# A change to a kernel

A Trainium2 kernel in raw Bass. Each change is traced through the code before it is run; then its result is given, and at the end why.

## The inputs

From the reference program:

~~~python
D_MODEL = 1024
BATCH = 1
SEQ = 256
DEPTH = 2
GRID_W = 64
ROPE_THETA = 10000.0
Q_BLOCK = 128
EPS = 1e-6
PLE_DIM = 256
MLA_HEADS = 8
MLA_Q_LORA = 256
MLA_KV_LORA = 128
MLA_NOPE = 64
MLA_ROPE = 32
MLA_V = 64
GLA_HEADS = 4
GLA_DK = 64
GLA_DV = 128
GLA_GATE_RANK = 16
GLA_GATE_NORM = 16.0
GLA_CHUNK = 64
GQA_HEADS = 16
GQA_KV_HEADS = 4
GQA_HEAD_DIM = 64
N_EXPERTS = 16
EC_CAPACITY_FACTOR = 2
EXPERT_FF = 1024
D_MIX = MLA_HEADS * MLA_V + GLA_HEADS * GLA_DV
EVEN_SPLITS = (MLA_Q_LORA, MLA_KV_LORA, MLA_ROPE,
               GLA_HEADS * GLA_DK, GLA_HEADS * GLA_DK, GLA_HEADS * GLA_DV,
               2 * GLA_GATE_RANK, GLA_HEADS * GLA_DV)
ODD_SPLITS = (GQA_HEADS * GQA_HEAD_DIM, GQA_KV_HEADS * GQA_HEAD_DIM, GQA_KV_HEADS * GQA_HEAD_DIM)
N_EVEN = (DEPTH + 1) // 2
N_ODD = DEPTH // 2
DEEPNORM_ALPHA = (2.0 * DEPTH) ** 0.25
DEEPNORM_BETA = (8.0 * DEPTH) ** -0.25
HEAD_DIM = 64
RET_HEADS = (3 * D_MODEL // 8) // HEAD_DIM
RET_CHUNK = 256
MOBA_TOPK = 3
def setup_inputs(seed=0):
    out = dict(first_inputs(seed))
    for name, value in second_inputs(seed + 1).items():
        if name != "x":
            out[name + "_2"] = value
    return out
def setup_inputs(seed=0):
    import zlib
    import numpy as np
    out = dict(_drawn_inputs(seed))
    spreads = {}
    factors = {'mla_q_norm': 8.0,
     'mla_kv_norm': 8.0,
     'gla_gate_w_fwd': 3.378,
     'gla_gate_b_fwd': 6.922,
     'gla_gate_w_bwd': 3.218,
     'gla_gate_b_bwd': 6.989,
     'gla_norm': 8.0,
     'gqa_q_norm': 8.0,
     'gqa_k_norm': 8.0,
     'ple_gate_b': 8.0,
     'ffn1_norm_2': 3.975,
     'conv_b_2': 2.946,
     'conv_ln_g_2': 28.35,
     'conv_ln_b_2': 26.001,
     'ffn2_norm_2': 5.069,
     'final_norm_2': 7.46,
     'mix_norm_2': 3.729}
    for name, (base, spread) in spreads.items():
        noise = np.random.default_rng([zlib.crc32(name.encode()), seed]).standard_normal(out[name].shape)
        drawn = base * np.exp(spread * noise) if base else spread * noise
        out[name] = __import__('jax').numpy.asarray(drawn.astype(out[name].dtype))
    for name, factor in factors.items():
        out[name] = (out[name] * factor).astype(out[name].dtype)
    return out
~~~

## The kernel

This version passes the check below. Parts that the changes do not touch are left out, as marked.

~~~python
import concourse.bass as bass
import concourse.mybir as mybir
import numpy as np
from concourse.alu_op_type import AluOpType as ALU
F32 = mybir.dt.float32
BF16 = mybir.dt.bfloat16
I32 = mybir.dt.int32
F32R = mybir.dt.float32r
ACT = mybir.ActivationFunctionType
AX = mybir.AxisListType.X
P = 128
SEQ = 256
TILES = SEQ // P
D = 1024
DC = D // P
DEPTH = 2
EPS = 1e-6
ALPHA = (2.0 * DEPTH) ** 0.25
BANK = 512
Q_LORA, KV_LORA, ROPE_A = 256, 128, 32
MLA_HEADS, NOPE, V_DIM = 8, 64, 64
# ... lines 22 to 27 stand in the diff
O_KPE = O_CKV + KV_LORA
O_GQ = O_KPE + ROPE_A
O_GK = O_GQ + GLA_HEADS * DK
O_GV = O_GK + GLA_HEADS * DK
O_LR = O_GV + GLA_HEADS * DV
O_GR = O_LR + 2 * RANK
EVEN_IN = O_GR + GLA_HEADS * DV
GQA_HEADS, KV_HEADS, HD = 16, 4, 64
# ... lines 36 to 41 left out
RW, MW = RET_HEADS * HD, MOBA_HEADS * HD
# ... lines 43 to 51 left out
    half = rot_dim // 2
# ... lines 53 to 57 left out
    same = (m // CHUNK) == (l // CHUNK)
# ... lines 59 to 78 left out
class Signal:
    def __init__(self, nc, name):
        self.sem = nc.alloc_semaphore(name)
        self.base = 0
    def at(self, n):
        return self.base + n
    def advance(self, n):
        self.base += n
class Chain:
    def __init__(self, nc, name):
        self.sem = nc.alloc_semaphore(name)
        self.steps = 0
    def link(self, engine, instruction):
        self.steps += 1
        instruction.then_inc(self.sem, 1)
        engine.wait_ge(self.sem, self.steps)
class WeightStream:
# ... lines 96 to 102 left out
    def add(self, loads, index, n_loads=1):
# ... lines 104 to 107 left out
    def take(self, n):
        self.taken += n
        return self.taken - n
# ... lines 111 to 125 left out
def plan_weights(nc, stream, t):
    def matrix(w, n, leading=0):
        widths = [min(BANK, n - n0) for n0 in range(0, n, BANK)]
        for i, width in enumerate(widths):
# ... lines 130 to 156 left out
    def ffn(which, layer):
# ... lines 158 to 162 left out
        def down(slot, f0):
# ... lines 164 to 183 left out
def build_program(nc, t, out):
# ... lines 185 to 191 left out
    x_cols = sb("x_cols", DC, SEQ)
    mix_cols = sb("mix_cols", DC, SEQ)
    ln_params = sb("ln_params", 2, D)
    ident = sb("ident", P)
    chunk_masks = sb("chunk_masks", 4, P)
# ... lines 197 to 200 left out
    ones_row = sb("ones_row", P)
# ... lines 202 to 206 left out
    arena_size = 18296
# ... lines 208 to 226 left out
    ps = nc.alloc_psum_tensor("psum", [P, 8, BANK], F32)
    signals = {}
    def signal(name):
        if name not in signals:
            signals[name] = Signal(nc, name)
        return signals[name]
    dve_chain, act_chain, pool_chain = (Chain(nc, n) for n in ("dve_chain", "act_chain", "pool_chain"))
# ... lines 234 to 240 left out
        def __init__(self, at=0):
            self.at = at
        def take(self, *dims):
            n = int(np.prod(dims))
            assert self.at + n <= arena_size, (self.at, n)
            flat = arena[:, self.at:self.at + n]
            self.at += n
            if len(dims) == 1:
                return flat
            names = "abcd"[:len(dims)]
            spec = f"p ({' '.join(names)}) -> p {' '.join(names)}"
            return flat.rearrange(spec, **dict(zip(names[1:], dims[1:])))
    def load_params(sp, *pairs):
        for dst, src in pairs:
            sp.dma_start(dst, src, allow_slow_non_contiguous=True).then_inc(params.sem, 16)
            params_count[0] += 16
    def setup_ready(engine):
        engine.wait_ge(setup_loaded.sem, 32)
    def params_ready(engine):
        engine.wait_ge(params.sem, params_count[0])
    def spread(row):
        return row.partition_broadcast(P) if len(row.shape) == 1 else row.broadcast_to([P, row.shape[-1]])
# ... lines 263 to 280 left out
        def _(pool):
            pool.memset(ones_row[:, :], 1.0)
            pool.memset(zeros_bf[:, :], 0.0)
            pool.memset(half_power[:, :], -0.5)
    def column_steps(src, high, low, gain=None, src_ready=()):
        turned, kept = signal("columns_turned"), signal("columns_high_kept")
# ... lines 287 to 296 left out
        def keep_high(act):
            if gain is not None:
                params_ready(act)
            for b in range(DC // 2):
# ... lines 301 to 303 left out
                else:
                    for c in (2 * b, 2 * b + 1):
                        last = act.activation(high[:, c, :], ps[:, b, c % 2 * SEQ:c % 2 * SEQ + SEQ], ACT.Copy,
                                              scale=gain[:, c:c + 1])
# ... lines 308 to 327 left out
            def _(sp):
                load_params(sp, *first_params)
                stream.issue(sp)
                load_params(sp, *more_params)
            @block.tensor
            def _(pe):
                turn(pe)
            @block.scalar
            def _(act):
                keep_high(act)
                ahead.first_high(act)
            @block.vector
            def _(dve):
                keep_low(dve)
                ahead.first_low(dve)
# ... lines 343 to 374 left out
        def products(self, pe, i, only=None):
# ... lines 376 to 405 left out
        return PartedProducts(stream.taken, n, x_hi, x_lo, banks, freed=signal("projection_kept"))
# ... lines 407 to 413 left out
            def _(sp):
                stream.issue(sp)
            @block.tensor
            def _(pe):
                for k in range(2 * units):
                    job.products(pe, k // 2, k % 2)
                    extra.get("tensor", nothing)(pe, k)
# ... lines 421 to 442 left out
            def _(dve):
                for k in range(2 * units):
                    if k > 1:
                        job.part_low(dve, k // 2, k % 2)
                    extra.get("vector", nothing)(dve, k)
            if "gpsimd" in extra:
                @block.gpsimd
                def _(pool):
                    extra["gpsimd"](pool)
# ... lines 452 to 457 left out
    def rotate(engine, first, second, cos, sin, scratch, chain=dve_chain):
# ... lines 459 to 488 left out
    def layer_norm_centre(act, y, stats, got, centred):
        act.wait_ge(got.sem, got.at(1))
        act.activation(y[:, 1, :], y[:, 1, :], ACT.Identity, scale=stats[:, 1, 14:15],
                       bias=stats[:, 1, 15:16]).then_inc(centred.sem, 1)
    def mix_products(job):
# ... lines 494 to 496 left out
        def dve_side(dve):
            for k in range(4):
                if k < 2:
                    chunks = slice(4 * k, 4 * k + 4)
                    dve_chain.link(dve, dve.tensor_copy(x_hi[:, chunks, :], mix_cols[:, chunks, :]))
                    dve.tensor_tensor(mix_lo[:, chunks, :], mix_cols[:, chunks, :], x_hi[:, chunks, :].bitcast(F32),
                                      ALU.subtract).then_inc(job.x_made.sem, 1)
# ... lines 504 to 513 left out
            def _(sp):
                stream.issue(sp)
            @block.tensor
            def _(pe):
                job.products(pe, 0), job.products(pe, 1)
            @block.scalar
            def _(act):
                act_side(act)
                layer_norm_centre(act, y, stats, got, centred)
# ... lines 523 to 538 left out
            def _(pool):
                layer_norm_root(pool, stats, wanted, got)
        job.close()
        job.x_made.advance(2), wanted.advance(1), got.advance(1), centred.advance(1)
    def attention(heads, q_of, k_of, v_of, mix_head, scale, masked, mem):
        deep = 4
        scores, norm, turned, kept, summed, stored = (signal(s) for s in (
# ... lines 546 to 552 left out
        with nc.Block() as block:
            @block.sync
            def _(sp):
                stream.issue(sp)
            @block.tensor
            def _(pe):
# ... lines 559 to 565 left out
                def turn(h):
# ... lines 567 to 573 left out
                    last.then_inc(turned.sem, 1)
# ... lines 575 to 592 left out
            def _(dve):
                def peaks(h):
                    dve.wait_ge(scores.sem, scores.at(h + 1))
                    src = ps[:, h % deep, :].rearrange("p (a k) -> p a k", a=TILES)
                    if masked:
                        if h >= deep:
                            dve.wait_ge(turned.sem, turned.at(h - deep + 1))
# ... lines 600 to 625 left out
            def _(act):
                def exps(h):
                    act.wait_ge(peak.sem, peak.at(h + 1))
                    if h >= deep:
                        act.wait_ge(turned.sem, turned.at(h - deep + 1))
                    for a in range(TILES):
                        src = e_buf[:, h % deep, a, 0:keys(a)] if masked else ps[:, h % deep, a * SEQ:(a + 1) * SEQ]
                        act.activation(e_buf[:, h % deep, a, 0:keys(a)], src, ACT.Exp,
                                       bias=small[:, h % deep, a, 1:2], scale=scale,
                                       accum_out=small[:, h % deep, a, 2:3]).then_inc(expd.sem, 1)
                def keep(h):
                    act.wait_ge(turned.sem, turned.at(h + 1))
# ... lines 638 to 646 left out
                def store(h):
                    act.wait_ge(summed.sem, summed.at(h + 1))
                    act.copy(mix_cols[:, (mix_head + h) // 2, :], ps[:, 6 + h // 2 % 2, 0:SEQ]).then_inc(stored.sem, 1)
# ... lines 650 to 660 left out
    def even_mixer():
        mem = Arena()
# ... lines 663 to 669 left out
        base = mem.at
        q = mem.take(TILES, MLA_HEADS, MLA_QK)
        kv = mem.take(TILES, MLA_HEADS, NOPE + V_DIM)
        k = mem.take(TILES, MLA_HEADS, MLA_QK)
# ... lines 674 to 679 stand in the diff
        sums = stat[:, 0:4]
        roots = stat[:, 4:8]
        unit = stream.take(1)
# ... lines 683 to 691 stand in the diff
                for a in range(TILES):
                    act.activation(latent[:, a, 0:Q_LORA], h[:, a, O_CQ:O_CQ + Q_LORA], ACT.Square,
                                   accum_out=sums[:, a:a + 1])
# ... lines 695 to 697 left out
                act.wait_ge(rooted.sem, rooted.at(1))
                act.wait_ge(squared.sem, squared.at(1))
                for a in range(TILES):
                    act.activation(latent[:, a, 0:Q_LORA], h[:, a, O_CQ:O_CQ + Q_LORA], ACT.Copy,
                                   scale=roots[:, a:a + 1])
                    last = act.activation(latent[:, a, Q_LORA:], h[:, a, O_CKV:O_CKV + KV_LORA], ACT.Copy,
                                          scale=roots[:, 2 + a:3 + a])
                last.then_inc(scaled.sem, 1)
                params_ready(act)
                for c in range(3):
                    act.wait_ge(turned.sem, turned.at(c + 1))
# ... lines 709 to 714 stand in the diff
                    else:
                        act.wait_ge(stream.used, unit + 1)
                    width = MLA_HEADS * MLA_QK // 2
                    for i in range(2):
                        act.copy(q[:, a, 4 * i:4 * i + 4, :],
                                 ps[:, 4 * a + i, 0:width].rearrange("p (h d) -> p h d", d=MLA_QK))
# ... lines 721 to 724 left out
                for g in range(MLA_HEADS):
                    act.wait_ge(turned.sem, turned.at(3 + g + 1))
                    dst = (q_cols if g < 4 else k_cols)[0:MLA_QK, 2 * (g % 4):2 * (g % 4) + 2, :]
# ... lines 728 to 744 stand in the diff
                uq = w[:, 0:2 * MLA_HEADS * MLA_QK].rearrange("p (c n) -> p c n", c=2)
# ... lines 746 to 751 stand in the diff
                                      uq[:, c, i * width:(i + 1) * width], start=c == 0, stop=c == 1)
                    for i in range(2):
                        last = pe.matmul(ps[:, 4 * a + 2 + i, :], latent_cols[:, 2, a * P:(a + 1) * P],
# ... lines 755 to 757 left out
                for g in range(MLA_HEADS):
                    src = q if g < 4 else k
                    for i in range(4):
                        hd, a = 2 * (g % 4) + i // 2, i % 2
                        last = pe.transpose(ps[0:MLA_QK, g, i * P:(i + 1) * P], src[:, a, hd, :], ident[:, :])
                    last.then_inc(turned.sem, 1)
            @block.vector
            def _(dve):
# ... lines 766 to 776 stand in the diff
                for a in range(TILES):
                    wide = [scratch[:, i, 0:MLA_HEADS * half].rearrange("p (h f) -> p h f", h=MLA_HEADS)
                            for i in range(4)]
                    cos, sin = (rope_mla[:, a, i:i + 1, :].broadcast_to([P, MLA_HEADS, half]) for i in range(2))
                    last = rotate(dve, q[:, a, :, NOPE:NOPE + half], q[:, a, :, NOPE + half:], cos, sin, wide)
                    if a == 0:
                        dve_chain.link(dve, last)
# ... lines 784 to 802 stand in the diff
        qk_cols = mem.take(2, pairs, SEQ)
# ... lines 804 to 833 stand in the diff
            def _(sp):
# ... lines 835 to 877 stand in the diff
                            for a in range(TILES):
                                last = pe.matmul(ps[:, 2 * d + hh, (2 * pr + a) * P:(2 * pr + a + 1) * P],
# ... lines 880 to 886 stand in the diff
                        bank = 4 + 2 * a + hh
                        cols = slice(pr * DV, (pr + 1) * DV)
# ... lines 889 to 899 left out
                last.then_inc(outs.sem, 1)
                pe.wait_ge(normed.sem, normed.at(1))
                for c in range(GLA_HEADS):
                    for a in range(TILES):
                        last = pe.transpose(ps[:, c // 2, c % 2 * SEQ + a * P:c % 2 * SEQ + (a + 1) * P],
                                            o[:, a, c * P:(c + 1) * P], ident[:, :])
                last.then_inc(mixed.sem, 1)
            @block.scalar
# ... lines 908 to 927 stand in the diff
                last.then_inc(exps.sem, 1)
# ... lines 929 to 935 stand in the diff
                act.wait_ge(mixed.sem, mixed.at(1))
                for c in range(0, GLA_HEADS, 2):
                    act.copy(mix_cols[:, 4 + c:6 + c, :], ps[:, c // 2, :].rearrange("p (c q) -> p c q", c=2))
            @block.gpsimd
            def _(pool):
                pool.wait_ge(squares.sem, squares.at(1))
                inverse_root(pool, roots, sums, DV).then_inc(rooted.sem, 1)
            @block.vector
            def _(dve):
                params_ready(dve)
                dve.wait_ge(silus.sem, silus.at(1))
                for a in range(TILES):
# ... lines 948 to 967 stand in the diff
                    for d in range(2):
                        n = order[d][step]
                        nxt, end = (n + 1, (n + 1) * CHUNK - 1) if d == 0 else (n - 1, n * CHUNK)
                        for pr in range(pairs):
                            update = ps[:, 2 * d + pr + 4 * (n % 2), n // 2 * DV:n // 2 * DV + DV]
                            if step == 0:
                                last = dve.tensor_copy(state[:, d, pr, nxt, :], update)
                            else:
                                last = dve.scalar_tensor_tensor(
                                    out=state[:, d, pr, nxt, :], in0=state[:, d, pr, n, :],
                                    scalar=up[:, d, pr, end:end + 1], in1=update, op0=ALU.mult, op1=ALU.add)
# ... lines 979 to 989 stand in the diff
                        cols = slice(hd * DV, (hd + 1) * DV)
                        last = dve.scalar_tensor_tensor(
                            out=o[:, a, cols], in0=ps[:, 4 + 2 * a + hd % 2, hd // 2 * DV:hd // 2 * DV + DV],
# ... lines 993 to 999 stand in the diff
    def odd_mixer():
        mem = Arena()
# ... lines 1002 to 1014 left out
        squares = mem.take(TILES * most * HD)
# ... lines 1016 to 1018 left out
        squared, summed, rooted, doubled, turned = (signal(s) for s in (
# ... lines 1020 to 1032 left out
        def sum_heads(dve, g):
            n = TILES * group_heads[g]
            dve.wait_ge(squared.sem, squared.at(g + 1))
            dve.tensor_reduce(stat_of(g, 0), squares[:, 0:n * HD].rearrange("p (h d) -> p h d", d=HD), AX,
                              ALU.add).then_inc(summed.sem, 1)
        def root_heads(pool, g):
            pool.wait_ge(summed.sem, summed.at(g + 1))
            inverse_root(pool, stat_of(g, 64), stat_of(g, 0), HD).then_inc(rooted.sem, 1)
        def rotate_heads(dve, g):
# ... lines 1042 to 1044 left out
            gain = gains[:, which:which + 1, :].rearrange("p (u v) d -> p u v d", u=1)
            dve.wait_ge(rooted.sem, rooted.at(g + 1))
# ... lines 1047 to 1069 left out
        with nc.Block() as block:
            @block.sync
            def _(sp):
                stream.issue(sp)
            @block.scalar
            def _(act):
                square_heads(act, 2)
                for b in range((GQA_HEADS // 2 + KV_HEADS) // 2):
                    act.wait_ge(turned.sem, turned.at(b + 1))
                    dst = q_cols[:, 2 * b:2 * b + 2, :] if b < GQA_HEADS // 4 else \
                        k_cols[:, 2 * b - GQA_HEADS // 2:2 * b - GQA_HEADS // 2 + 2, :]
                    act.copy(dst, ps[:, b, :].rearrange("p (c q) -> p c q", c=2))
            @block.vector
            def _(dve):
                sum_heads(dve, 2)
                rotate_heads(dve, 2)
                for a in range(TILES):
                    last = dve.tensor_copy(k_twice[:, a], heads_of(2, h)[:, a].rearrange("p h (u d) -> p h u d", u=1)
                                           .broadcast_to([P, KV_HEADS, 2, HD]))
                last.then_inc(doubled.sem, 1)
            @block.gpsimd
            def _(pool):
                root_heads(pool, 2)
            @block.tensor
            def _(pe):
                for b in range((GQA_HEADS // 2 + KV_HEADS) // 2):
# ... lines 1096 to 1103 left out
                    last.then_inc(turned.sem, 1)
# ... lines 1105 to 1109 left out
        half = lambda i: slice(i % 2 * HD, i % 2 * HD + HD)
# ... lines 1111 to 1147 left out
    def experts(layer):
        mem = Arena()
# ... lines 1150 to 1173 left out
        bias = Arena(loop_end - D).take(D)
# ... lines 1175 to 1180 left out
        class first_parts:
            @staticmethod
            def first_high(act):
                act.wait_ge(routers_loaded.sem, 16 * DEPTH)
                act.copy(router_hi[:, :, :], router).then_inc(router_high.sem, 1)
# ... lines 1186 to 1199 left out
        logits, affs, turned, ranked, turned_back, hot, gathered, kept, four, spread_s = (signal(s) for s in (
# ... lines 1201 to 1210 left out
            def _(sp):
                stream.issue(sp)
# ... lines 1213 to 1362 left out
            def _(pool):
                pool.memset(ones, 1.0).then_inc(ones_made.sem, 1)
# ... lines 1365 to 1380 left out
            def _(sp):
                if tables:
                    tables.load(sp)
                with sp.Fori(0, EXPERTS - 1) as e:
                    for k in range(6):
                        sp.wait_ge(used, e * 6 + (first + k + 1))
                        stream.load(sp, first + k, e + 1)
                stream.issued = first + 6 * EXPERTS
                stream.issue(sp)
# ... lines 1390 to 1452 left out
            def _(pool):
                with pool.Fori(0, EXPERTS) as e:
                    pool.wait_ge(used, e * 6 + (first - 2))
                    pool.tensor_copy(tokens_now.rearrange("p c (u s) -> p c u s", u=1),
                                     picked_cols[:, :, bass.ds(e, 1), :]).then_inc(token_set.sem, 1)
                    pool.wait_ge(used, e * 6 + (first + 1))
                    pool.tensor_copy(back_now.rearrange("p (u q) -> p u q", u=1),
                                     spread_back[:, bass.ds(e, 1), :]).then_inc(back_set.sem, 1)
# ... lines 1461 to 1468 left out
            def _(sp):
                stream.issue(sp)
# ... lines 1471 to 1484 left out
            def _(act):
                layer_norm_centre(act, rest, stats, got, centred)
            @block.gpsimd
            def _(pool):
                layer_norm_root(pool, stats, wanted, got)
# ... lines 1490 to 1493 left out
        squares, rooted = signal("squares_summed"), signal("root_ready")
        scaled = [signal(f"tile_{a}_scaled") for a in range(TILES)]
# ... lines 1496 to 1498 left out
            def _(sp):
                load_params(sp, (norm_cols[:, :], gain_row.rearrange("(c p) -> p c", p=P)), *more_params)
                stream.issue(sp)
            @block.tensor
            def _(pe):
                turn(pe)
            @block.scalar
            def _(act):
                for a in range(TILES):
                    last = act.activation(normed[:, a, :], x[:, a, :], ACT.Square, accum_out=sums[:, a:a + 1])
                last.then_inc(squares.sem, 1)
                ahead.first_high(act)
                act.wait_ge(rooted.sem, rooted.at(1))
                act.activation(normed[:, 0, :], x[:, 0, :], ACT.Copy, scale=roots[:, 0:1]).then_inc(scaled[0].sem, 1)
                keep_high(act)
            @block.vector
            def _(dve):
                ahead.first_low(dve)
                dve.wait_ge(rooted.sem, rooted.at(1))
                dve.tensor_scalar(normed[:, 1, :], x[:, 1, :], roots[:, 1:2], None,
                                  ALU.mult).then_inc(scaled[1].sem, 1)
                keep_low(dve)
            @block.gpsimd
            def _(pool):
                pool.wait_ge(squares.sem, squares.at(1))
                inverse_root(pool, roots, sums, D).then_inc(rooted.sem, 1)
# ... lines 1525 to 1527 left out
        mem = Arena(13312)
# ... lines 1529 to 1688 left out
    def second_mixer(layer):
        mem = Arena()
# ... lines 1691 to 1699 left out
        qk_cols = mem.take(4 * RW // P, SEQ)
        after = mem.at
# ... lines 1702 to 1768 left out
        turned, rotated_ret, rotated_moba = (signal(s) for s in (
            "columns_turned", "retention_heads_rotated", "block_heads_rotated"))
        means, centre_ready, sq, variances, rooted, scaled = (signal(s) for s in (
            "means_ready", "centred_ready", "squares_made", "variances_ready", "root_ready", "tokens_scaled"))
        with nc.Block() as block:
            @block.sync
            def _(sp):
                load_params(sp, (decay, t["c_decay"].rearrange("h a p q -> p h a q")))
                stream.issue(sp)
# ... lines 1778 to 1784 left out
            def _(act):
# ... lines 1786 to 1788 left out
                act.activation(root, ps[:, 7, :].rearrange("p (c q) -> p c q", c=2), ACT.Sqrt,
                               bias=EPS).then_inc(rooted.sem, 1)
                for g in range(n_chunks // 2):
                    act.wait_ge(turned.sem, turned.at(g + 1))
                    act.copy(qk_cols[:, 2 * g:2 * g + 2, :], ps[:, g, :].rearrange("p (c q) -> p c q", c=2))
                params_ready(act)
                act.wait_ge(scaled.sem, scaled.at(1))
                for c in range(2):
                    act.activation(mix_cols[:, 2 * RW // P + c, :], centred[:, c, :], ACT.Silu,
                                   scale=conv_norm[:, 0, c:c + 1], bias=conv_norm[:, 1, c:c + 1])
            @block.vector
            def _(dve):
                dve.wait_ge(means.sem, means.at(1))
                dve.tensor_tensor(centred, acc, ps[:, 6, :].rearrange("p (c q) -> p c q", c=2),
                                  ALU.subtract).then_inc(centre_ready.sem, 1)
# ... lines 1804 to 1808 left out
                dve.wait_ge(rooted.sem, rooted.at(1))
                dve.wait_ge(centre_ready.sem, centre_ready.at(1))
                dve_chain.link(dve, dve.reciprocal(root, root))
                dve.tensor_tensor(centred, centred, root, ALU.mult).then_inc(scaled.sem, 1)
            @block.gpsimd
            def _(pool):
                for a in range(TILES):
                    last = rotate_heads(pool, pool_chain, a, o_mq, moba_scratch[:, a], ROT_RET, ROT_MOBA)
                last.then_inc(rotated_moba.sem, 1)
            @block.tensor
            def _(pe):
# ... lines 1820 to 1824 left out
                for g in range(n_chunks // 2):
# ... lines 1826 to 1834 left out
                    last.then_inc(turned.sem, 1)
# ... lines 1836 to 1838 left out
        mem = Arena(after)
        s_buf = mem.take(2, TILES, SEQ)
        y = mem.take(TILES, RW)
        squares = mem.take(TILES, RW)
        sums, roots = stat[:, 0:TILES * RET_HEADS], stat[:, 16:16 + TILES * RET_HEADS]
        scores, decayed, outs, squared, summed, rooted, normed, mixed = (signal(s) for s in (
# ... lines 1845 to 1847 left out
        with nc.Block() as block:
            @block.sync
            def _(sp):
                stream.issue(sp)
            @block.tensor
            def _(pe):
# ... lines 1854 to 1862 left out
                def sum_values(h):
# ... lines 1864 to 1868 left out
                    last.then_inc(outs.sem, 1)
# ... lines 1870 to 1881 left out
            def _(dve):
                params_ready(dve)
                for h in range(RET_HEADS):
                    dve.wait_ge(scores.sem, scores.at(h + 1))
                    if h >= 2:
                        dve.wait_ge(outs.sem, outs.at(h - 1))
# ... lines 1888 to 1892 left out
                dve.tensor_reduce(sums.rearrange("p (a h) -> p a h", a=TILES),
                                  squares.rearrange("p a (h d) -> p a h d", d=HD), AX, ALU.add).then_inc(summed.sem, 1)
                dve.wait_ge(rooted.sem, rooted.at(1))
# ... lines 1896 to 1903 left out
            def _(act):
                act.wait_ge(outs.sem, outs.at(RET_HEADS))
                act.activation(squares, ps[:, 4:4 + TILES, 0:RW], ACT.Square).then_inc(squared.sem, 1)
                act.wait_ge(mixed.sem, mixed.at(1))
                act.copy(mix_cols[:, 0:2, :], ps[:, 2, :].rearrange("p (c q) -> p c q", c=2))
                act.copy(mix_cols[:, 2, :], ps[:, 3, 0:SEQ])
            @block.gpsimd
            def _(pool):
                pool.wait_ge(summed.sem, summed.at(1))
                inverse_root(pool, roots, sums, HD).then_inc(rooted.sem, 1)
        scores.advance(RET_HEADS), decayed.advance(RET_HEADS), outs.advance(RET_HEADS)
        squared.advance(1), summed.advance(1), rooted.advance(1), normed.advance(1), mixed.advance(1)
        half = lambda i: slice(i % 2 * HD, i % 2 * HD + HD)
# ... lines 1917 to 1923 left out
            def _(sp):
                stream.issue(sp)
            @block.tensor
            def _(pe):
                job.products(pe, 0), job.products(pe, 1)
            @block.scalar
            def _(act):
                act_side(act)
            @block.vector
            def _(dve):
                dve_side(dve)
                for h in range(2):
                    job.wait(dve, h)
                    for a in range(TILES):
                        cols = slice(h * BANK, (h + 1) * BANK)
                        dve.tensor_tensor(x[:, a, cols], x[:, a, cols], ps[:, 2 * h + a, :], ALU.add)
        job.close()
        job.x_made.advance(2)
    def final_norm():
        normed = Arena().take(TILES, D)
        sums, roots = stat[:, 0:TILES], stat[:, TILES:2 * TILES]
        squares, rooted, done, stored = (signal(s) for s in ("squares_summed", "root_ready", "tokens_scaled",
                                                            "output_stored"))
        with nc.Block() as block:
            @block.sync
            def _(sp):
                load_params(sp, (ln_params[:, 0, :], spread(t["final_norm_2"])))
                for a in range(TILES):
                    sp.wait_ge(done.sem, done.at(a + 1))
                    sp.dma_start(out[0, a * P:(a + 1) * P, :], normed[:, a, :]).then_inc(stored.sem, 16)
                sp.wait_ge(stored.sem, 16 * TILES)
            @block.scalar
            def _(act):
                for a in range(TILES):
                    last = act.activation(normed[:, a, :], x[:, a, :], ACT.Square, accum_out=sums[:, a:a + 1])
                last.then_inc(squares.sem, 1)
            @block.gpsimd
            def _(pool):
                pool.wait_ge(squares.sem, squares.at(1))
                inverse_root(pool, roots, sums, D).then_inc(rooted.sem, 1)
            @block.vector
            def _(dve):
                params_ready(dve)
                dve.wait_ge(rooted.sem, rooted.at(1))
# ... lines 1968 to 1975 stand in the diff
    mix_out_norm()
    experts(1)
    for layer in range(DEPTH):
# ... lines 1979 to 2000 left out
~~~

## The check

Each version is built for the chip and then run in the instruction-level simulator with its race detector on. The run must end, and the outputs must be finite and agree with the reference within bounds. A version can fail by a data race, a semaphore race, a deadlock, NaN or inf, wrong values, a read of memory that it has not written, or a refusal by the build. The simulator fills memory that was never written with NaN and refuses most reads of bytes that still belong to an earlier tile. The race detector takes semaphore waits and drains, with what follows from them, as order. Queue order serves between TensorE's matmuls and transposes, except in the row-tile case below; on another engine it does not order a compute instruction's write after an earlier compute instruction's read, whatever the distance. It also counts as data races, when nothing orders them, two engines on one PSUM bank and 32-partition quadrant, reads included; two matmuls from different row tiles of one tiling mode into one bank and quadrant; and two Pool instructions in which different Q7 cores both read or both write the same 16 partitions, the cores being counted from each operand's start partition. A wait on an engine's compute instruction covers its earlier compute instructions. Most reads of SBUF or PSUM bytes last written under another tensor's name are refused, padding included.

## Change 1, to the kernel above

~~~diff
--- before.py
+++ after.py
@@ -22,6 +22,7 @@
 MLA_QK = NOPE + ROPE_A
 GLA_HEADS, DK, DV, RANK, CHUNK = 4, 64, 128, 16, 64
 N_CHUNKS = SEQ // CHUNK
+GLA_WIDTH = GLA_HEADS * DK
 GATE_NORM = 16.0
 O_CQ = 0
 O_CKV = O_CQ + Q_LORA
@@ -674,6 +675,12 @@
         q_cols = mem.take(MLA_HEADS, SEQ)
         k_cols = mem.take(MLA_HEADS, SEQ)
         mem_att = mem.at
+        gla_mem = Arena(arena_size - 2000)
+        gate_w = gla_mem.take(2 * GLA_WIDTH)
+        gla_gain = gla_mem.take(DV)
+        lr_cols = gla_mem.take(SEQ)
+        log_a = gla_mem.take(TILES, 2 * GLA_WIDTH)
+        soft = x_cols[:, 0:TILES * 2, :].rearrange("p (a c) q -> p a (c q)", a=TILES)
         latent = mem.take(TILES, Q_LORA + KV_LORA)
         latent_cols = mem.take(3, SEQ)
         scratch = mem.take(4, TILES * MLA_HEADS * ROPE_A // 2)
@@ -683,9 +690,18 @@
         squared, rooted, scaled, turned, taken, ready, kept, k_made, qk_made, freed = (signal(s) for s in (
             "squares_summed", "root_ready", "latents_scaled", "columns_turned", "latents_turned", "up_projected",
             "up_kept", "k_heads_ready", "qk_heads_ready", "head_columns_kept"))
+        cleared, lr_turned, lr_kept, gate_logits, logits_taken, soft_made = (signal(s) for s in (
+            "gate_weights_cleared", "gate_inputs_turned", "gate_inputs_kept", "gate_logits", "gate_logits_taken",
+            "soft_parts"))
         with nc.Block() as block:
             @block.sync
             def _(sp):
+                sp.wait_ge(cleared.sem, cleared.at(1))
+                load_params(sp, (gate_w[0:RANK, 0:GLA_WIDTH], t["gla_gate_w_fwd"][0]),
+                            (gate_w[RANK:2 * RANK, GLA_WIDTH:], t["gla_gate_w_bwd"][0]),
+                            (gate_w[2 * RANK:2 * RANK + 1, 0:GLA_WIDTH], t["gla_gate_b_fwd"]),
+                            (gate_w[2 * RANK:2 * RANK + 1, GLA_WIDTH:], t["gla_gate_b_bwd"]),
+                            (gla_gain, spread(t["gla_norm"][0])))
                 stream.issue(sp)
             @block.scalar
             def _(act):
@@ -709,6 +725,9 @@
                     last = act.activation(latent_cols[:, c, :], ps[:, c, 0:SEQ], ACT.Copy,
                                           scale=norm_cols[:, c:c + 1])
                 last.then_inc(taken.sem, 1)
+                act.wait_ge(logits_taken.sem, logits_taken.at(1))
+                act_chain.link(act, act.activation(soft, soft, ACT.Exp, scale=-1.0))
+                act.activation(soft, soft, ACT.Ln, bias=1.0).then_inc(soft_made.sem, 1)
                 for a in range(TILES):
                     if a == 0:
                         act.wait_ge(ready.sem, ready.at(1))
@@ -728,17 +747,30 @@
                     act.copy(dst, ps[0:MLA_QK, g, :].rearrange("p (h q) -> p h q", h=2))
             @block.gpsimd
             def _(pool):
+                pool.memset(gate_w, 0.0).then_inc(cleared.sem, 1)
+                pool.wait_ge(cleared.sem, cleared.at(1))
+                pool.memset(lr_cols[2 * RANK:2 * RANK + 1, :], 1.0)
                 pool.wait_ge(squared.sem, squared.at(1))
                 inverse_root(pool, roots[:, 0:2], sums[:, 0:2], Q_LORA)
                 inverse_root(pool, roots[:, 2:4], sums[:, 2:4], KV_LORA).then_inc(rooted.sem, 1)
             @block.tensor
             def _(pe):
+                for a in range(TILES):
+                    last = pe.transpose(ps[0:2 * RANK, 7, a * P:(a + 1) * P], h[:, a, O_LR:O_LR + 2 * RANK],
+                                        ident[:, :])
+                last.then_inc(lr_turned.sem, 1)
                 pe.wait_ge(scaled.sem, scaled.at(1))
                 for c in range(3):
                     for a in range(TILES):
                         last = pe.transpose(ps[:, c, a * P:(a + 1) * P], latent[:, a, c * P:(c + 1) * P],
                                             ident[:, :])
                     last.then_inc(turned.sem, 1)
+                params_ready(pe)
+                pe.wait_ge(lr_kept.sem, lr_kept.at(1))
+                for a in range(TILES):
+                    last = pe.matmul(ps[:, 5 + a, :], lr_cols[0:2 * RANK + 1, a * P:(a + 1) * P],
+                                     gate_w[0:2 * RANK + 1, :], start=True, stop=True)
+                last.then_inc(gate_logits.sem, 1)
                 pe.wait_ge(taken.sem, taken.at(1))
                 stream.wait(pe, unit)
                 w = stream.slot(unit)
@@ -746,6 +778,8 @@
                 ukv = w[:, 2 * MLA_HEADS * MLA_QK:2 * MLA_HEADS * MLA_QK + D]
                 width = MLA_HEADS * MLA_QK // 2
                 for a in range(TILES):
+                    if a == 1:
+                        pe.wait_ge(logits_taken.sem, logits_taken.at(1))
                     for i in range(2):
                         for c in range(2):
                             pe.matmul(ps[:, 4 * a + i, 0:width], latent_cols[:, c, a * P:(a + 1) * P],
@@ -766,11 +800,20 @@
                 half = ROPE_A // 2
                 kpe = h[:, :, O_KPE:O_KPE + ROPE_A]
                 small = [scratch[:, i, 0:TILES * half].rearrange("p (a f) -> p a f", a=TILES) for i in range(4)]
+                dve.wait_ge(lr_turned.sem, lr_turned.at(1))
+                dve.tensor_copy(lr_cols[0:2 * RANK, :], ps[0:2 * RANK, 7, 0:SEQ]).then_inc(lr_kept.sem, 1)
                 dve_chain.link(dve, rotate(dve, kpe[:, :, 0:half], kpe[:, :, half:], rope_mla[:, :, 0, :],
                                            rope_mla[:, :, 1, :], small))
                 for a in range(TILES):
                     dve.tensor_copy(k[:, a, :, NOPE:], kpe[:, a, :].rearrange("p (u r) -> p u r", u=1)
                                     .broadcast_to([P, MLA_HEADS, ROPE_A]))
+                dve.wait_ge(gate_logits.sem, gate_logits.at(1))
+                logits = ps[:, 5:5 + TILES, :]
+                dve_chain.link(dve, dve.tensor_scalar(log_a, logits, 0.0, None, ALU.min))
+                dve.scalar_tensor_tensor(out=soft, in0=log_a, scalar=-2.0, in1=logits, op0=ALU.mult,
+                                         op1=ALU.add).then_inc(logits_taken.sem, 1)
+                dve.wait_ge(soft_made.sem, soft_made.at(1))
+                dve.tensor_tensor(log_a, log_a, soft, ALU.subtract)
                 dve.wait_ge(kept.sem, kept.at(TILES))
                 for a in range(TILES):
                     dve.tensor_copy(k[:, a, :, 0:NOPE], kv[:, a, :, 0:NOPE])
@@ -784,19 +827,14 @@
                 last.then_inc(qk_made.sem, 1)
         squared.advance(1), rooted.advance(1), scaled.advance(1), turned.advance(3 + MLA_HEADS)
         taken.advance(1), ready.advance(1), kept.advance(TILES), qk_made.advance(1)
+        for s in (cleared, lr_turned, lr_kept, gate_logits, logits_taken, soft_made):
+            s.advance(1)
         attention(MLA_HEADS, lambda i: q_cols[0:MLA_QK, i, :], lambda i: k_cols[0:MLA_QK, i, :],
                   lambda i, b: kv[:, b, i, NOPE:], 0, MLA_QK ** -0.5, False, Arena(mem_att))
-        return h, base
-    def gla(h, base):
+        return h, base, log_a, gla_gain
+    def gla(h, base, log_a, gain):
         mem = Arena(base)
-        width = GLA_HEADS * DK
-        pairs = GLA_HEADS // 2
-        gate_w = mem.take(2 * width)
-        gate_b = mem.take(2 * width)
-        gain = mem.take(DV)
-        lr_cols = mem.take(SEQ)
-        log_a = mem.take(TILES, 2 * width)
-        soft = mem.take(TILES, 2 * width)
+        width, pairs = GLA_WIDTH, GLA_HEADS // 2
         up = mem.take(2, pairs, SEQ)
         down = mem.take(2, pairs, SEQ)
         tail = mem.take(TILES, 2, width)
@@ -804,30 +842,17 @@
         q_up = mem.take(2, pairs, SEQ)
         state = mem.take(2, pairs, N_CHUNKS, DV)
         o = mem.take(TILES, GLA_HEADS * DV)
+        scrap = mem.take(DV)
         gate = mem.take(TILES, GLA_HEADS * DV)
         att = x_cols[:, :, :].rearrange("p c q -> p (c q)").rearrange("p (g i l) -> p g i l", g=4, i=4)
         sums, roots = stat[:, 0:8], stat[:, 8:16]
-        cleared = signal("gate_weights_cleared")
-        with nc.Block() as block:
-            @block.gpsimd
-            def _(pool):
-                pool.memset(gate_w, 0.0).then_inc(cleared.sem, 1)
-            @block.sync
-            def _(sp):
-                sp.wait_ge(cleared.sem, cleared.at(1))
-                load_params(sp, (gate_w[0:RANK, 0:width], t["gla_gate_w_fwd"][0]),
-                            (gate_w[RANK:2 * RANK, width:], t["gla_gate_w_bwd"][0]),
-                            (gate_b[0:1, 0:width], t["gla_gate_b_fwd"]),
-                            (gate_b[0:1, width:], t["gla_gate_b_bwd"]),
-                            (gain, spread(t["gla_norm"][0])))
-        cleared.advance(1)
-        turned, taken, gates, softs, logs, cums, exps, tails = (signal(s) for s in (
-            "columns_turned", "columns_taken", "gate_logits", "soft_parts", "log_decays", "decays_summed",
-            "decay_factors", "decayed_keys"))
+        turned, taken, cums, exps, scaled, tails = (signal(s) for s in (
+            "columns_turned", "columns_taken", "decays_summed", "decay_factors", "columns_decayed",
+            "decayed_keys"))
         silus, gains, ups, states, atts, masked, outs, squares, rooted, normed, mixed = (signal(s) for s in (
             "gates_activated", "gates_scaled", "updates_ready", "states_ready", "chunk_scores", "chunk_scores_masked",
             "chunk_outputs", "squares_summed", "root_ready", "outputs_normed", "outputs_turned"))
-        updates = [(d, pr, hh, n) for par in range(2) for d in range(2) for pr in range(pairs) for hh in range(2)
+        updates = [(d, pr, hh, n) for par in (1, 0) for d in range(2) for pr in range(pairs) for hh in range(2)
                    for n in range(par, N_CHUNKS, 2) if n != (N_CHUNKS - 1 if d == 0 else 0)]
         with nc.Block() as block:
             @block.sync
@@ -835,43 +860,28 @@
                 stream.issue(sp)
             @block.tensor
             def _(pe):
-                for a in range(TILES):
-                    pe.transpose(ps[0:2 * RANK, 0, a * P:(a + 1) * P], h[:, a, O_LR:O_LR + 2 * RANK], ident[:, :])
                 for i, off in enumerate((O_GQ, O_GK)):
                     for pr in range(pairs):
                         for a in range(TILES):
                             last = pe.transpose(ps[:, 1 + i, pr * SEQ + a * P:pr * SEQ + (a + 1) * P],
                                                 h[:, a, off + pr * P:off + (pr + 1) * P], ident[:, :])
                 last.then_inc(turned.sem, 1)
-                params_ready(pe)
-                pe.wait_ge(taken.sem, taken.at(1))
-                for a in range(TILES):
-                    pe.matmul(ps[:, 3 + a, :], lr_cols[0:2 * RANK, a * P:(a + 1) * P], gate_w[0:2 * RANK, :],
-                              start=True, stop=False)
-                    last = pe.matmul(ps[:, 3 + a, :], ones_row[0:1, :], gate_b[0:1, :], start=False, stop=True)
-                last.then_inc(gates.sem, 1)
-                pe.wait_ge(logs.sem, logs.at(1))
                 for d in range(2):
                     for pr in range(pairs):
                         for a in range(TILES):
-                            pe.matmul(ps[:, 5 + d, pr * SEQ + a * P:pr * SEQ + (a + 1) * P],
-                                      log_a[:, a, d * width + pr * P:d * width + (pr + 1) * P],
-                                      chunk_masks[:, d, :], start=True, stop=True)
+                            last = pe.matmul(ps[:, 5 + d, pr * SEQ + a * P:pr * SEQ + (a + 1) * P],
+                                             log_a[:, a, d * width + pr * P:d * width + (pr + 1) * P],
+                                             chunk_masks[:, d, :], start=True, stop=True)
+                    last.then_inc(cums.sem, 1)
                 for a in range(TILES):
                     for d in range(2):
                         last = pe.matmul(ps[:, 7 * a, d * width:(d + 1) * width], chunk_masks[:, 2 + d, :],
                                          log_a[:, a, d * width:(d + 1) * width], start=True, stop=True)
                 last.then_inc(cums.sem, 1)
-                pe.wait_ge(tails.sem, tails.at(1))
-                for d, pr, hh, n in updates:
-                    half = slice(n % 2 * CHUNK, n % 2 * CHUNK + CHUNK)
-                    hd = 2 * pr + hh
-                    last = pe.matmul(ps[hh * DK:(hh + 1) * DK, 2 * d + pr + 4 * (n % 2), n // 2 * DV:n // 2 * DV + DV],
-                                     tail[half, n // 2, d, hd * DK:(hd + 1) * DK],
-                                     h[half, n // 2, O_GV + hd * DV:O_GV + (hd + 1) * DV], start=True, stop=True)
-                last.then_inc(ups.sem, 1)
-                pe.wait_ge(states.sem, states.at(1))
                 for d in range(2):
+                    pe.wait_ge(scaled.sem, scaled.at(d + 1))
+                    if d == 0:
+                        pe.wait_ge(exps.sem, exps.at(3))
                     for hh in range(2):
                         half = slice(hh * DK, (hh + 1) * DK)
                         for pr in range(pairs):
@@ -880,7 +890,17 @@
                                                  down[half, d, pr, a * P:(a + 1) * P],
                                                  q_up[half, d, pr, a * P:(a + 1) * P], start=True, stop=True)
                         last.then_inc(atts.sem, 1)
-                pe.wait_ge(masked.sem, masked.at(4))
+                pe.wait_ge(tails.sem, tails.at(1))
+                for i, (d, pr, hh, n) in enumerate(updates):
+                    if i == len(updates) // 2:
+                        pe.wait_ge(masked.sem, masked.at(4))
+                    half = slice(n % 2 * CHUNK, n % 2 * CHUNK + CHUNK)
+                    hd = 2 * pr + hh
+                    last = pe.matmul(ps[hh * DK:(hh + 1) * DK, 2 * d + pr + 4 * (n % 2), n // 2 * DV:n // 2 * DV + DV],
+                                     tail[half, n // 2, d, hd * DK:(hd + 1) * DK],
+                                     h[half, n // 2, O_GV + hd * DV:O_GV + (hd + 1) * DV], start=True, stop=True)
+                last.then_inc(ups.sem, 1)
+                pe.wait_ge(states.sem, states.at(1))
                 for a in range(TILES):
                     for hd in range(GLA_HEADS):
                         pr, hh = hd // 2, hd % 2
@@ -908,20 +928,15 @@
             def _(act):
                 act.activation(gate, h[:, :, O_GR:O_GR + GLA_HEADS * DV], ACT.Silu).then_inc(silus.sem, 1)
                 act.wait_ge(turned.sem, turned.at(1))
-                act.copy(lr_cols[0:2 * RANK, :], ps[0:2 * RANK, 0, 0:SEQ]).then_inc(taken.sem, 1)
                 act.activation(qk_cols[:, 0], ps[:, 1, :].rearrange("p (c q) -> p c q", c=pairs), ACT.Copy,
                                scale=DK ** -0.5)
-                act.copy(qk_cols[:, 1], ps[:, 2, :].rearrange("p (c q) -> p c q", c=pairs))
-                act.wait_ge(gates.sem, gates.at(1))
-                z = ps[:, 3:3 + TILES, :]
-                act_chain.link(act, act.activation(soft, z, ACT.Abs))
-                act_chain.link(act, act.activation(soft, soft, ACT.Exp, scale=-1.0))
-                act.activation(soft, soft, ACT.Ln, bias=1.0).then_inc(softs.sem, 1)
-                act.wait_ge(cums.sem, cums.at(1))
+                act.copy(qk_cols[:, 1], ps[:, 2, :].rearrange("p (c q) -> p c q", c=pairs)).then_inc(taken.sem, 1)
                 for d in range(2):
+                    act.wait_ge(cums.sem, cums.at(d + 1))
                     cum = ps[:, 5 + d, :].rearrange("p (c q) -> p c q", c=pairs)
                     act.activation(up[:, d], cum, ACT.Exp, scale=1.0 / GATE_NORM)
-                    act.activation(down[:, d], cum, ACT.Exp, scale=-1.0 / GATE_NORM)
+                    act.activation(down[:, d], cum, ACT.Exp, scale=-1.0 / GATE_NORM).then_inc(exps.sem, 1)
+                act.wait_ge(cums.sem, cums.at(3))
                 for a in range(TILES):
                     last = act.activation(tail[:, a], ps[:, 7 * a, :].rearrange("p (d f) -> p d f", d=2), ACT.Exp,
                                           scale=1.0 / GATE_NORM)
@@ -929,7 +944,7 @@
                 act.wait_ge(outs.sem, outs.at(1))
                 for a in range(TILES):
                     for hd in range(GLA_HEADS):
-                        last = act.activation(soft[:, 0, 0:DV], ps[:, 4 + 2 * a + hd % 2, hd // 2 * DV:hd // 2 * DV + DV],
+                        last = act.activation(scrap, ps[:, 4 + 2 * a + hd % 2, hd // 2 * DV:hd // 2 * DV + DV],
                                               ACT.Square, accum_out=sums[:, GLA_HEADS * a + hd:GLA_HEADS * a + hd + 1])
                         act_chain.link(act, last)
                 act.copy(sums[:, 0:1], sums[:, 0:1]).then_inc(squares.sem, 1)
@@ -948,20 +963,22 @@
                     view = gate[:, a, :].rearrange("p (h e) -> p h e", e=DV)
                     dve.tensor_tensor(view, view, gain.rearrange("p (u e) -> p u e", u=1)
                                       .broadcast_to([P, GLA_HEADS, DV]), ALU.mult)
-                dve.wait_ge(softs.sem, softs.at(1))
-                for a in range(TILES):
-                    last = dve.scalar_tensor_tensor(out=log_a[:, a, :], in0=ps[:, 3 + a, :], scalar=0.0,
-                                                    in1=soft[:, a, :], op0=ALU.min, op1=ALU.subtract)
-                last.then_inc(logs.sem, 1)
-                dve.wait_ge(exps.sem, exps.at(1))
+                dve.wait_ge(taken.sem, taken.at(1))
                 for d in range(2):
+                    dve.wait_ge(exps.sem, exps.at(d + 1))
                     dve.tensor_tensor(q_up[:, d], qk_cols[:, 0], up[:, d], ALU.mult)
-                    dve.tensor_tensor(down[:, d], qk_cols[:, 1], down[:, d], ALU.mult)
+                    dve.tensor_tensor(down[:, d], qk_cols[:, 1], down[:, d], ALU.mult).then_inc(scaled.sem, 1)
+                dve.wait_ge(exps.sem, exps.at(3))
                 for a in range(TILES):
                     for d in range(2):
                         last = dve.tensor_tensor(tail[:, a, d, :], tail[:, a, d, :], h[:, a, O_GK:O_GK + width],
                                                  ALU.mult)
                 last.then_inc(tails.sem, 1)
+                for g in range(4):
+                    dve.wait_ge(atts.sem, atts.at(g + 1))
+                    mask = chunk_masks[:, g // 2:g // 2 + 1, :].broadcast_to([P, 4, P])
+                    dve.tensor_tensor(att[:, g], ps[:, g, :].rearrange("p (i l) -> p i l", i=4), mask,
+                                      ALU.mult).then_inc(masked.sem, 1)
                 dve.wait_ge(ups.sem, ups.at(1))
                 order = {0: range(0, N_CHUNKS - 1), 1: range(N_CHUNKS - 1, 0, -1)}
                 for step in range(N_CHUNKS - 1):
@@ -979,11 +996,6 @@
                     if step < N_CHUNKS - 2:
                         dve_chain.link(dve, last)
                 last.then_inc(states.sem, 1)
-                for g in range(4):
-                    dve.wait_ge(atts.sem, atts.at(g + 1))
-                    mask = chunk_masks[:, g // 2:g // 2 + 1, :].broadcast_to([P, 4, P])
-                    dve.tensor_tensor(att[:, g], ps[:, g, :].rearrange("p (i l) -> p i l", i=4), mask,
-                                      ALU.mult).then_inc(masked.sem, 1)
                 dve.wait_ge(rooted.sem, rooted.at(1))
                 for a in range(TILES):
                     for hd in range(GLA_HEADS):
@@ -993,7 +1005,8 @@
                             scalar=roots[:, GLA_HEADS * a + hd:GLA_HEADS * a + hd + 1], in1=gate[:, a, cols],
                             op0=ALU.mult, op1=ALU.mult)
                 last.then_inc(normed.sem, 1)
-        for s in (turned, taken, gates, softs, logs, cums, exps, tails, silus, ups, states, outs, squares, rooted,
+        scaled.advance(2), cums.advance(3), exps.advance(3)
+        for s in (turned, taken, tails, silus, ups, states, outs, squares, rooted,
                   normed, mixed):
             s.advance(1)
         atts.advance(4), masked.advance(4)
@@ -1968,8 +1981,8 @@
                 for a in range(TILES):
                     dve.scalar_tensor_tensor(out=normed[:, a, :], in0=x[:, a, :], scalar=roots[:, a:a + 1],
                                              in1=ln_params[:, 0, :], op0=ALU.mult, op1=ALU.mult).then_inc(done.sem, 1)
-    h, base = even_mixer()
-    gla(h, base)
+    h, base, log_decays, gla_gain = even_mixer()
+    gla(h, base, log_decays, gla_gain)
     mix_out_norm()
     experts(0)
     odd_mixer()
~~~

### Trace

1. The hunks, in order.
- New constant `GLA_WIDTH` = 256.
- `even_mixer` takes `gate_w`, `gla_gain`, `lr_cols`, `log_a` from `Arena(arena_size - 2000)`; `soft` aliases `x_cols[:, 0:4, :]`.
- Six new signals; SP waits on `cleared`, then loads the gate weights, with the biases in row 32 of `gate_w`.
- ACT: Exp and Ln on `soft`, after `logits_taken`.
- Pool: memset of `gate_w` (increments `cleared`), self-wait, memset of `lr_cols[32:33]` to 1.0. PE: transposes into bank 7, gate matmuls (K = 33) into banks 5 and 6.
- PE waits on `logits_taken` before the a = 1 up-projection.
- DVE: copy of bank 7 into `lr_cols[0:32]`, min, `soft`, subtract into `log_a`.
- `gla` loses the gate buffers and the clearing block, gains `scrap` and `scaled`; `updates` runs parity 1 first.
- `gla` PE: `cums` counts 3, scores move ahead of updates, new waits on `scaled`, `exps`; the wait on `masked` moves into the updates loop.
- `gla` ACT and DVE: `taken` moves to the bank 2 copy, `exps` counts 3, masking moves ahead of the states; advances and call site follow.

2. Arena. Start 18296 − 2000 = 16296. Takes: 512 + 128 + 256 + 1024 = 1920, ending at 18216, inside 18296. Does `mem` reach 16296? From `base`: q 1536, kv 2048, k 1536, q_cols 2048, k_cols 2048 = 9216; latent 768, latent_cols 768, scratch 4 × 256 = 1024, giving base + 11776. `h` holds at least 2 × 1984 = 3968, which gives 15744, below 16296. The lines that fix `base` and the size of the attention buffers are left out.

3. Who writes `lr_cols` before the gate matmul? The matmul reads `lr_cols[0:2 * RANK + 1, a * P:(a + 1) * P]`, rows 0 to 32. Rows 0 to 31 come from the DVE copy, which carries `.then_inc(lr_kept.sem, 1)`, and PE has `pe.wait_ge(lr_kept.sem, lr_kept.at(1))`. That part is closed. Row 32 comes from `pool.memset(lr_cols[2 * RANK:2 * RANK + 1, :], 1.0)`, which carries no increment.

4. Does a chain reach that memset anyway? A later Pool increment is `inverse_root(pool, roots[:, 2:4], ...).then_inc(rooted.sem, 1)`, and a wait on an engine's compute instruction covers its earlier compute instructions. ACT has `act.wait_ge(rooted.sem, rooted.at(1))`, then increments `scaled`; PE has `pe.wait_ge(scaled.sem, scaled.at(1))` before the latent transposes, so before the gate matmul. Row 32 is ordered through rooted → scaled.

5. Pool neighbours. The memset of `gate_w` and the memset of row 32 are separated by `pool.wait_ge(cleared.sem, ...)`. Between the row-32 memset and the first `inverse_root` stands only `pool.wait_ge(squared.sem, ...)`, an ACT signal that does not cover the memset. The check counts cores from each operand's start partition. The memset starts at partition 32, so core 0 writes into partitions 32 to 47. `inverse_root` writes `roots[:, 0:2]`, a slice of `stat` over 128 partitions from partition 0, where core 2 writes partitions 32 to 47. Two Pool instructions, different cores, both writing the same 16 partitions, no wait between them: this matches the check's race rule as worded, which names partitions and not bytes. The Trainium skill, GPSIMD Engine Reference, states that consecutive Pool instructions are no barrier between cores. The body of `inverse_root` is left out; its output operand is printed, and the call passes no chain.

6. `gate_w`. Memset, then `cleared` = 1, then SP's DMAs; PE has `params_ready(pe)`. The SP function is traced first, so `params_count` includes the five new loads, and every waiter in the block waits for the full count. The bias rows meet the ones row at K index 32, which gives the same sum as the removed second matmul.

7. Banks 5, 6, 7 in the MLA block. Bank 7: PE transposes, `lr_turned`, DVE copy, `lr_kept`; the later up-projection into `ps[:, 4 * a + 2 + i]` (a = 1, i = 1: bank 7) follows PE's wait on `lr_kept`. Banks 5 and 6: gate matmuls, `gate_logits`, two DVE reads, `logits_taken`. For a = 0 the up-projection writes banks 0 to 3; for a = 1 banks 4 to 7, behind `pe.wait_ge(logits_taken.sem, ...)`. Each DVE instruction has one PSUM input.

8. `soft` and `log_a`. log_a = min(z, 0), linked; soft = −2·min(z, 0) + z = |z|. ACT waits on `logits_taken`, Exp(−|z|), link, Ln(1 + ·), `soft_made`. DVE waits on `soft_made`, which follows its own read of `log_a` through `logits_taken`, so the subtract is ordered. Shape of `soft`: 4 × 256 regrouped as 2 × 512, equal to `log_a`. Cycle? ACT increments `taken` before waiting on `logits_taken`; that needs `gate_logits`, which needs `scaled`, `lr_kept` and the params, none behind ACT's wait. DVE waits on `kept` only after `soft_made`. No deadlock.

9. `gla` banks. PE writes 1, 2 (`turned`), 5 (`cums` 1), 6 (`cums` 2), 0 and 7 (`cums` 3). Scores for d = 0 write banks 0 and 1 after `scaled` 1 and `exps` 3. `exps` 3 covers ACT's reads of banks 0, 7, 5, 6, 1, 2. Scores for d = 1 write banks 2, 3 after `scaled` 2. `q_up` and `down` are covered by `scaled`, which sits on the later DVE instruction.

10. `updates`. Parity 1: d = 0 keeps n = 1 (4 entries), d = 1 keeps n = 1, 3 (8 entries), total 12. Parity 0: d = 0 keeps n = 0, 2 (8), d = 1 keeps n = 2 (4), total 12. So i = 0 to 11 write banks 4 to 7 after `tails`, which follows `exps` 3; i = 12 waits on `masked` 4 and then writes banks 0 to 3, which DVE has finished masking. DVE masks before waiting on `ups`, so no cycle. The output matmuls into banks 4 to 7 follow `states`.

11. Counts and the removed block. `cums` 3, `exps` 2 + 1 = 3, `scaled` 2, `taken` 1, all equal to the advances. The removed block carried the wait on `cleared`, now in the earlier block. `scrap` writes are linked one by one. `att` overwrites `soft` only in a later block.

12. Weighing. Bank use, counts and values close on printed lines. The open place is step 5: the row-32 memset and the following `inverse_root` are adjacent Pool instructions with different start partitions and no covering wait, unordered on every schedule and early in the first mixer. The diff guards the first pair of memsets with a self-wait but not this pair. A link inside the unprinted helper would come after its first instruction at best. The forecast is a data race between Q7 cores on partitions 32 to 47.

Verdict before the run: it fails with a data race (chance of passing: 30 in 100).

### Result

The version failed with a data race.

~~~text
RaceCondition: Serialization hazard (Pool instruction with Q7 core 0 writing SBUF partitions 32-47 then Pool instruction with Q7 core 2 writing SBUF partitions 32-47): the earlier instruction is Pool instruction #9 and engine Pool is only synchronized with Pool instructions through #8 when the current instruction issues; two Q7 cores both reading, or both writing, the same 16 SBUF partitions at the same time can corrupt data and hang the Pool engine (seen on trn2 hardware). Make the Pool engine wait for the earlier instruction's completion before it issues the current one.
Earlier instruction:
I-517 :  PL Memset wait:S[gate_weights_cleared]>=1 out=[dt.float32@arena_set+602408:[[18296, 1], [1, 256]]] mode=Const constant=1065353216 
Current instruction:
I-519 :  PL TensorScalarPtr wait:S[squares_summed]>=1 out=[dt.float32@stat_set+4:[[128, 128], [1, 2]]] in=[dt.float32@stat_set:[[128, 128], [1, 2]], 0.00390625, 0.000001] op0=AluOpType.mult reverse0=False op1=AluOpType.add reverse1=False apply_transpose=False is_tensor_scalar_addr=False is_scalar_tensor_tensor=False is_tensor_tensor_scan=False negate_second_output=False  update:S[pool_chain]++1
~~~

## Trying a fix

Step 5 found it. The earlier instruction is I-517, Pool #9, the memset of `lr_cols[2 * RANK:2 * RANK + 1, :]`; I-519 writes `stat_set+4` with core 2. Pool is synchronized only through #8, and I-519 waits on `squares_summed`, so #9 needs a completion wait.

~~~diff
--- before.py
+++ after.py
@@ -750,5 +750,5 @@
                 pool.memset(gate_w, 0.0).then_inc(cleared.sem, 1)
                 pool.wait_ge(cleared.sem, cleared.at(1))
-                pool.memset(lr_cols[2 * RANK:2 * RANK + 1, :], 1.0)
+                pool_chain.link(pool, pool.memset(lr_cols[2 * RANK:2 * RANK + 1, :], 1.0))
                 pool.wait_ge(squared.sem, squared.at(1))
                 inverse_root(pool, roots[:, 0:2], sums[:, 0:2], Q_LORA)
~~~

`link` gives the row-32 memset an increment and makes Pool wait for it before `inverse_root`. `pool_chain` is counted while tracing, so later steps shift together and the count stays right; the wait depends only on Pool itself and adds no cycle. The arena takes stay unchanged. The remaining risk is a fault this race hid, chiefly an overlap of the unprinted attention buffers with `log_a` or `gla_gain`; the printed bank, count and value arguments favour a pass. Chance of passing: 77 in 100.

The patched version passed the check.

The run confirms that Pool's wait for the row-32 memset removes the reported race and that no other fault shows in the check; the patched version was not run on a chip. The patch cures the fault with a real completion wait. It gives up only Pool's freedom to issue `inverse_root` before the memset is done, and keeps the whole change. The printed code shows no other pair of this kind to mend.

## Why change 1 failed

The deciding rule comes from the check and the message: two Pool instructions may not have different cores both read or both write the same 16 partitions unordered, whatever the bytes, and cores are counted from each operand's start partition. The Trainium skill, GPSIMD Engine Reference, states that consecutive Pool instructions are no barrier between cores. Before the change `inverse_root` was the first Pool work of that block. The message reports corruption and hangs seen on trn2 hardware, so the hazard is real on a chip; this kernel on a chip: not run.

The trace in hindsight. Step 5 decided it. It rested on the left-out body of `inverse_root`; the message settles that point, since the first instruction there waits only on `squares_summed` and updates `pool_chain` after itself, as step 12 supposed. Step 2 rested on left-out lines for `base` and the attention buffers; the patched version keeps that layout and passes, so the simulator found no overlap that does harm. The trace named no second fault, and the run shows none.

To carry over. When a change adds or moves a Pool compute instruction, count the cores from the start partition of each operand, and do the same for the Pool instructions not yet ordered with it. If different cores both read or both write the same 16 partitions, look for a drain or a wait by Pool that covers the earlier instruction's completion, directly or through a later Pool instruction; a wait on another engine's signal does not serve unless that signal itself follows the completion.
